# Early loading of the first two output-projection weight blocks during the last part of attention

A Trainium2 kernel in raw Bass, reviewed for correctness before it was run.

## The reference

~~~python
import math
import jax, jax.numpy as jnp
from jax import lax
import numpy as np
D_MODEL = 1024
BATCH = 1
SEQ = 1024
DEPTH = 1
DEC_BATCH = 1
DEC_SEQ = 512
PAST_LEN = 128
D_FF = 2816
N_HEADS_A = 8
N_KV_A = 2
HEAD_DIM_A = 64
GROUP_A = N_HEADS_A // N_KV_A
WINDOW = 128
BLOCK = 128
N_HEADS_B = 8
Q_LORA = 256
KV_LORA = 128
NOPE_B = 64
ROPE_B = 32
QK_DIM_B = NOPE_B + ROPE_B
V_DIM_B = 64
ROPE_THETA = 10000.0
EPS = 1e-6
A_Q = N_HEADS_A * HEAD_DIM_A
A_KV = N_KV_A * HEAD_DIM_A
IN_WIDTH = A_Q + 2 * A_KV + Q_LORA + KV_LORA + ROPE_B
MIX_WIDTH = N_HEADS_A * HEAD_DIM_A + N_HEADS_B * V_DIM_B
N_MOD = 9
kernel_name = "hymba_swa_mla_macaron_adaln_encoder"
def rmsnorm(x, g):
    xf = x.astype(jnp.float32)
    y = xf * lax.rsqrt(jnp.mean(xf * xf, axis=-1, keepdims=True) + EPS)
    return (y * g.astype(jnp.float32)).astype(x.dtype)
def modulate(h, shift, scale):
    return h * (1 + scale[:, None, :]) + shift[:, None, :]
def rope(x):
    S, d = x.shape[1], x.shape[-1]
    pos = jnp.arange(S, dtype=jnp.float32)
    inv = ROPE_THETA ** (-jnp.arange(0, d, 2, dtype=jnp.float32) / d)
    ang = pos[:, None] * inv[None, :]
    cos = jnp.cos(ang)[None, :, None, :]
    sin = jnp.sin(ang)[None, :, None, :]
    xf = x.astype(jnp.float32)
    x1, x2 = xf[..., : d // 2], xf[..., d // 2:]
    out = jnp.concatenate([x1 * cos - x2 * sin, x2 * cos + x1 * sin], axis=-1)
    return out.astype(x.dtype)
def swiglu(h, wg, wu, wd):
    return (jax.nn.silu(h @ wg) * (h @ wu)) @ wd
def window_attention(q, k, v, sink):
    B, S, H, d = q.shape
    nb = S // BLOCK
    qb = q.reshape(B, nb, BLOCK, N_KV_A, GROUP_A, d)
    pad = ((0, 0), (BLOCK, BLOCK), (0, 0), (0, 0))
    kp = jnp.pad(k, pad).reshape(B, nb + 2, BLOCK, N_KV_A, d)
    vp = jnp.pad(v, pad).reshape(B, nb + 2, BLOCK, N_KV_A, d)
    kw = jnp.concatenate([kp[:, :-2], kp[:, 1:-1], kp[:, 2:]], axis=2)
    vw = jnp.concatenate([vp[:, :-2], vp[:, 1:-1], vp[:, 2:]], axis=2)
    s = jnp.einsum('bnqhgd,bnjhd->bnhgqj', qb, kw).astype(jnp.float32) / math.sqrt(d)
    qi = jnp.arange(BLOCK)[:, None]
    kj = jnp.arange(3 * BLOCK)[None, :]
    band = jnp.abs(kj - BLOCK - qi) <= WINDOW
    kpos = jnp.arange(nb)[:, None] * BLOCK + jnp.arange(3 * BLOCK)[None, :] - BLOCK
    inside = (kpos >= 0) & (kpos < S)
    mask = band[None, :, :] & inside[:, None, :]
    s = jnp.where(mask[None, :, None, None, :, :], s, -1e30)
    sk = sink.astype(jnp.float32).reshape(N_KV_A, GROUP_A)[None, None, :, :, None, None]
    m = jnp.maximum(jnp.max(s, axis=-1, keepdims=True), sk)
    p = jnp.exp(s - m)
    p = p / (jnp.sum(p, axis=-1, keepdims=True) + jnp.exp(sk - m))
    o = jnp.einsum('bnhgqj,bnjhd->bnqhgd', p.astype(v.dtype), vw)
    return o.reshape(B, S, H * d)
def dense_attention(q, k, v):
    B, S, H, dq = q.shape
    nb = S // BLOCK
    qb = q.reshape(B, nb, BLOCK, H, dq).transpose(1, 0, 2, 3, 4)
    scale = 1.0 / math.sqrt(dq)
    def one(qblk):
        s = jnp.einsum('bqhd,bkhd->bhqk', qblk, k).astype(jnp.float32) * scale
        p = jax.nn.softmax(s, axis=-1)
        return jnp.einsum('bhqk,bkhd->bqhd', p.astype(v.dtype), v)
    o = lax.map(one, qb)
    return o.transpose(1, 0, 2, 3, 4).reshape(B, S, H * v.shape[-1])
def token_mixing(h, w_in, swa_q_norm, swa_k_norm, swa_sink, mla_q_lora_norm, mla_w_uq,
                 mla_kv_lora_norm, mla_w_ukv, mla_q_norm, mla_k_norm, w_out):
    B, S, _ = h.shape
    z = h @ w_in
    cuts = np.cumsum([A_Q, A_KV, A_KV, Q_LORA, KV_LORA]).tolist()
    qa, ka, va, cq, ckv, kr = jnp.split(z, cuts, axis=-1)
    qa = rope(rmsnorm(qa.reshape(B, S, N_HEADS_A, HEAD_DIM_A), swa_q_norm))
    ka = rope(rmsnorm(ka.reshape(B, S, N_KV_A, HEAD_DIM_A), swa_k_norm))
    va = va.reshape(B, S, N_KV_A, HEAD_DIM_A)
    oa = window_attention(qa, ka, va, swa_sink)
    qb = (rmsnorm(cq, mla_q_lora_norm) @ mla_w_uq).reshape(B, S, N_HEADS_B, QK_DIM_B)
    kv = (rmsnorm(ckv, mla_kv_lora_norm) @ mla_w_ukv).reshape(B, S, N_HEADS_B, NOPE_B + V_DIM_B)
    k_nope, vb = kv[..., :NOPE_B], kv[..., NOPE_B:]
    k_rope = jnp.broadcast_to(kr[:, :, None, :], (B, S, N_HEADS_B, ROPE_B))
    kb = jnp.concatenate([k_nope, k_rope], axis=-1)
    qb = rmsnorm(qb, mla_q_norm)
    kb = rmsnorm(kb, mla_k_norm)
    qb = jnp.concatenate([qb[..., :NOPE_B], rope(qb[..., NOPE_B:])], axis=-1)
    kb = jnp.concatenate([kb[..., :NOPE_B], rope(kb[..., NOPE_B:])], axis=-1)
    ob = dense_attention(qb, kb, vb)
    return jnp.concatenate([oa, ob], axis=-1) @ w_out
def setup_inputs(seed: int = 0) -> dict:
    key = jax.random.key(seed)
    ks = jax.random.split(key, 32)
    f32 = jnp.float32
    def nrm(k, shape, std):
        return jax.random.normal(k, shape, f32) * std
    def gain(k, dim):
        return 1.0 + 0.02 * jax.random.normal(k, (DEPTH, dim), f32)
    L = DEPTH
    return {
        "x_prompt": nrm(ks[0], (BATCH, SEQ, D_MODEL), 1.0),
        "x_sample": nrm(ks[1], (DEC_BATCH, DEC_SEQ, D_MODEL), 1.0),
        "c_prompt": nrm(ks[2], (BATCH, D_MODEL), 1.0),
        "c_sample": nrm(ks[3], (DEC_BATCH, D_MODEL), 1.0),
        "ada_w": nrm(ks[4], (L, D_MODEL, N_MOD * D_MODEL), D_MODEL ** -0.5),
        "ada_b": nrm(ks[5], (L, N_MOD * D_MODEL), 0.02),
        "ffn1_norm": gain(ks[6], D_MODEL),
        "ffn1_wg": nrm(ks[7], (L, D_MODEL, D_FF), D_MODEL ** -0.5),
        "ffn1_wu": nrm(ks[8], (L, D_MODEL, D_FF), D_MODEL ** -0.5),
        "ffn1_wd": nrm(ks[9], (L, D_FF, D_MODEL), D_FF ** -0.5),
        "mix_norm": gain(ks[10], D_MODEL),
        "w_in": nrm(ks[11], (L, D_MODEL, IN_WIDTH), D_MODEL ** -0.5),
        "swa_q_norm": gain(ks[12], HEAD_DIM_A),
        "swa_k_norm": gain(ks[13], HEAD_DIM_A),
        "swa_sink": nrm(ks[14], (L, N_HEADS_A), 0.5),
        "mla_q_lora_norm": gain(ks[15], Q_LORA),
        "mla_w_uq": nrm(ks[16], (L, Q_LORA, N_HEADS_B * QK_DIM_B), Q_LORA ** -0.5),
        "mla_kv_lora_norm": gain(ks[17], KV_LORA),
        "mla_w_ukv": nrm(ks[18], (L, KV_LORA, N_HEADS_B * (NOPE_B + V_DIM_B)), KV_LORA ** -0.5),
        "mla_q_norm": gain(ks[19], QK_DIM_B),
        "mla_k_norm": gain(ks[20], QK_DIM_B),
        "w_out": nrm(ks[21], (L, MIX_WIDTH, D_MODEL), MIX_WIDTH ** -0.5),
        "ffn2_norm": gain(ks[22], D_MODEL),
        "ffn2_wg": nrm(ks[23], (L, D_MODEL, D_FF), D_MODEL ** -0.5),
        "ffn2_wu": nrm(ks[24], (L, D_MODEL, D_FF), D_MODEL ** -0.5),
        "ffn2_wd": nrm(ks[25], (L, D_FF, D_MODEL), D_FF ** -0.5),
        "final_norm": gain(ks[26], D_MODEL),
    }
def reference(x_prompt, x_sample, c_prompt, c_sample, ada_w, ada_b, ffn1_norm, ffn1_wg, ffn1_wu,
              ffn1_wd, mix_norm, w_in, swa_q_norm, swa_k_norm, swa_sink, mla_q_lora_norm, mla_w_uq,
              mla_kv_lora_norm, mla_w_ukv, mla_q_norm, mla_k_norm, w_out, ffn2_norm, ffn2_wg,
              ffn2_wu, ffn2_wd, final_norm):
    def trunk(x, c):
        for l in range(DEPTH):
            mod = jax.nn.silu(c) @ ada_w[l] + ada_b[l]
            sh1, sc1, g1, sh2, sc2, g2, sh3, sc3, g3 = jnp.split(mod, N_MOD, axis=-1)
            h = modulate(rmsnorm(x, ffn1_norm[l]), sh1, sc1)
            x = x + 0.5 * g1[:, None, :] * swiglu(h, ffn1_wg[l], ffn1_wu[l], ffn1_wd[l])
            h = modulate(rmsnorm(x, mix_norm[l]), sh2, sc2)
            y = token_mixing(h, w_in[l], swa_q_norm[l], swa_k_norm[l], swa_sink[l],
                             mla_q_lora_norm[l], mla_w_uq[l], mla_kv_lora_norm[l], mla_w_ukv[l],
                             mla_q_norm[l], mla_k_norm[l], w_out[l])
            x = x + g2[:, None, :] * y
            h = modulate(rmsnorm(x, ffn2_norm[l]), sh3, sc3)
            x = x + 0.5 * g3[:, None, :] * swiglu(h, ffn2_wg[l], ffn2_wu[l], ffn2_wd[l])
            x = rmsnorm(x, final_norm[l])
        return x
    y_prompt = trunk(x_prompt, c_prompt)
    y_sample = trunk(x_sample, c_sample)
    return (y_prompt, y_sample)
_drawn_inputs = setup_inputs
def setup_inputs(seed=0):
    import zlib
    import numpy as np
    out = dict(_drawn_inputs(seed))
    spreads = {}
    factors = {'ffn1_norm': 6.682,
     'mix_norm': 8.0,
     'swa_q_norm': 8.0,
     'swa_k_norm': 8.0,
     'swa_sink': 8.0,
     'mla_q_lora_norm': 8.0,
     'mla_kv_lora_norm': 8.0,
     'mla_q_norm': 8.0,
     'mla_k_norm': 8.0,
     'ffn2_norm': 7.522,
     'final_norm': 2.823}
    for name, (base, spread) in spreads.items():
        noise = np.random.default_rng([zlib.crc32(name.encode()), seed]).standard_normal(out[name].shape)
        drawn = base * np.exp(spread * noise) if base else spread * noise
        out[name] = __import__('jax').numpy.asarray(drawn.astype(out[name].dtype))
    for name, factor in factors.items():
        out[name] = (out[name] * factor).astype(out[name].dtype)
    return out
~~~

## The kernel before

This version passed the check below.

Parts that the change does not touch are left out, as marked.

~~~python
from contextlib import ExitStack
import concourse.bass as bass
import numpy as np
from concourse import mybir
F32 = mybir.dt.float32
F32R = mybir.dt.float32r
BF16 = mybir.dt.bfloat16
ALU = mybir.AluOpType
ACT = mybir.ActivationFunctionType
AX_X = mybir.AxisListType.X
P = 128
D = 1024
KD = D // P
S_PROMPT, S_SAMPLE = 1024, 512
TOK = S_PROMPT + S_SAMPLE
CH = 512
NCH = TOK // CH
NT = TOK // P
TPC = CH // P
F = 2816
FT = F // P
N_MOD = 9
NJ = N_MOD * KD
EPS = 1e-6
HA, KVA, DA = 8, 2, 64
HB, NOPE, ROPE, VB = 8, 64, 32, 64
QKB = NOPE + ROPE
QL, KVL = 256, 128
W_IN = HA * DA + 2 * KVA * DA + QL + KVL + ROPE
SH1, SC1, G1, SH2, SC2, G2, SH3, SC3, G3 = range(N_MOD)
ROW_G = NJ
ROW_QL = ROW_G + 3 * KD
ROW_KVL = ROW_QL + QL // P
ROW_QN = ROW_KVL + 1
ROW_KN = ROW_QN + 1
ROW_C = ROW_KN + 1
NROW = ROW_C + 2 * KD
QR, MR = 4, 6
ER, HR = 3, 4
PV_LAG = 3
VHL = 2 * VB + 2
AR = 3
ADA_FIRST = 3 * KD
ADA_ITS = 8
ADA_PER = (NJ - ADA_FIRST) // ADA_ITS
ADA_AT = 10
QB = 32
ADA_N = KD + 2
def build(nc, io):
    with ExitStack() as ctx:
        def sem(name):
            return ctx.enter_context(nc.semaphore(name))
        def sb(scope, name, shape, dt=F32):
            return scope.enter_context(nc.sbuf_tensor(name, shape, dt))
        PS = ctx.enter_context(nc.psum_tensor("PS", [P, 8, 512], F32))
# ... lines 56 to 63 left out
        with ExitStack() as sX:
            XT_r = sb(sX, "XT_r", [P, KD, TOK], F32R)
        XT = sb(ctx, "XT", [P, KD, TOK])
        def placed(offset, items):
            with ExitStack() as e:
                if offset:
                    e.enter_context(nc.sbuf_tensor(f"pad_{items[0][0]}", [P, offset // 4], F32))
                return [e.enter_context(nc.sbuf_tensor(name, shape, dt)) for name, shape, dt in items]
        HW = 2 * KD * TOK * 4
        s0 = ExitStack()
        ada_w_sb = sb(s0, "ada_w_sb", [P, 2, KD, NCH, CH])
        s0.close()
        sH = ExitStack()
        H_hi = sb(sH, "H_hi", [P, KD, TOK], F32R)
        H_lo = sb(sH, "H_lo", [P, KD, TOK], F32R)
        s1 = ExitStack()
        XR = 4
        x_in = sb(s1, "x_in", [P, XR, D])
        s1.close()
        sW = ExitStack()
        W_hi = sb(sW, "W_hi", [P, 3, KD * P], F32R)
        W_lo = sb(sW, "W_lo", [P, 3, KD * P], F32R)
        raw = sb(sW, "raw", [P, 2, KD * P])
        ada_r = sb(sW, "ada_r", [P, AR, 2, P])
        ada_acc = sb(sW, "ada_acc", [P, 2, 2, P])
        s3 = ExitStack()
        hid_hi = sb(s3, "hid_hi", [P, 2, TOK], F32R)
        s3t = ExitStack()
        hid_g = sb(s3t, "hid_g", [P, 2, TOK])
        s3t.close()
        hid_lo = sb(s3, "hid_lo", [P, 2, TOK], F32R)
        s3.close()
        sW.close()
        sA = ExitStack()
        q_ring = sb(sA, "q_ring", [P, QR, 2, CH], F32R)
        k_hi = sb(sA, "k_hi", [P, 2 * S_PROMPT], F32R)
        k_lo = sb(sA, "k_lo", [P, 2 * S_PROMPT], F32R)
        vv = sb(sA, "vv", [P, 2, S_PROMPT // P, 2, VHL], F32R)
        acc = sb(sA, "acc", [P, 2, CH])
        o_sb = sb(sA, "o_sb", [P, 2 * CH])
        sA.close()
        sH.close()
        sS = ExitStack()
        sb(sS, "o_swa_hi", [P, KD // 2, TOK], F32R)
        swa_ka = sb(sS, "swa_ka", [P, NT, KVA, P], F32R)
        swa_kb = sb(sS, "swa_kb", [P, NT, KVA, P], F32R)
        sb(sS, "o_swa_lo", [P, KD // 2, TOK], F32R)
        swa_v = sb(sS, "swa_v", [P, NT, KVA, DA + 2], F32R)
        q_swa = sb(sS, "q_swa", [P, QR, 2, CH], F32R)
        sS.close()
        mask3, = placed(HW + 24576, [("mask3", [P, 3, P], F32)])
        mbuf, esink, rden, mask, ident16, sink = placed(HW + 58560, [
            ("mbuf", [P, MR, QKB + 8], F32), ("esink", [P, MR, 4], F32), ("rden", [P, 2, 4], F32),
            ("mask", [P, 2, P], BF16), ("ident16", [P, P], BF16), ("sink", [P, HA], F32)])
        uq_hi, uq_lo, ukv_hi, ukv_lo, win_hi, win_lo = placed(0, [
            ("uq_hi", [P, 2, HB * QKB], F32R), ("uq_lo", [P, 2, HB * QKB], F32R),
            ("ukv_hi", [P, HB * (NOPE + VB)], F32R), ("ukv_lo", [P, HB * (NOPE + VB)], F32R),
            ("win_hi", [P, KD, W_IN], F32R), ("win_lo", [P, KD, W_IN], F32R)])
        uq_in, = placed(6144, [("uq_in", [P, 2, HB * QKB], F32)])
        ukv_in, = placed(16384, [("ukv_in", [P, HB * (NOPE + VB)], F32)])
        win_in, krr, st, krs, kr_t, kr_r = placed(58368, [
            ("win_in", [P, KD, W_IN], F32), ("krr", [P, NT, ROPE], F32), ("st", [P, 32], F32), ("krs", [P, 16], F32),
            ("kr_t", [P, ROPE], F32), ("kr_r", [P, ROPE], F32)])
        ada_row, = placed(HW + 32768, [("ada_row", [2, 2, CH], F32)])
        rstd, = placed(HW + 39936, [("rstd", [P, NCH, CH], F32)])
        x_sq, = placed(HW + 50176, [("x_sq", [P, 4, CH], F32)])
        xn2, = placed(HW + 32768, [("xn2", [P, 2, CH], F32)])
        xn, rows = placed(HW + 56320, [("xn", [P, 2, CH], F32), ("rows", [P, P], F32)])
        x_junk, = placed(HW + 46080, [("x_junk", [P, 2, D], F32)])
        diag, = placed(HW + 56320, [("diag", [P, 2 * TPC, P], F32)])
        x_stat, = placed(HW + 60928, [("x_stat", [P, NT, 2], F32)])
        YR = 4
        y_sb, y_sq, fgain = placed(0, [("y_sb", [P, YR, D], F32), ("y_sq", [P, 2, D], F32), ("fgain", [P, D], F32)])
        y_st, = placed(HW + 24576, [("y_st", [P, NT, 2], F32)])
        hn, qT_st, ht_hi, kT_st = placed(HW, [
            ("hn", [P, KD, P], F32), ("qT_st", [QKB, 2, HB, P], F32R), ("ht_hi", [P, KD, P], F32R),
            ("kT_st", [QKB, 2, HB, P], F32R)])
        rstd_m, gw_a, gw_b, rope_in, ropeb_in, tab_a, tab_bk, tab_bq, cT_hi, cT_lo = placed(HW + 24576, [
            ("rstd_m", [P, TOK], F32), ("gw_a", [P, 2, 2, DA], F32), ("gw_b", [P, 2, 2, ROPE], F32),
            ("rope_in", [P, 2 * DA + 2 * ROPE], F32), ("ropeb_in", [P, 2 * ROPE], F32),
            ("tab_a", [P, 2, 2, DA], F32), ("tab_bk", [P, 2, ROPE], F32), ("tab_bq", [P, 2, ROPE], F32),
            ("cT_hi", [P, 3, P], F32R), ("cT_lo", [P, 3, P], F32R)])
        z_sb, z_sq, sw_hl, qb_sb, kb_sb = placed(HW + 37888, [
            ("z_sb", [P, W_IN], F32), ("z_sq", [P, 5 * P], F32), ("sw_hl", [P, 2, 5 * P], F32R),
            ("qb_sb", [P, HB, QKB], F32), ("kb_sb", [P, HB, QKB], F32)])
        ht_lo, = placed(HW + 58560, [("ht_lo", [P, KD, P], F32R)])
        m_sq = kb_sb
        vb_hl, vb_out = XT_r[:, :, 0:VHL], XT_r[:, :, 0:VHL].bitcast(F32)
        def spare(k, i, at=XT_r):
            return at[:, k, CH + i * CH:CH + (i + 1) * CH]
        def e_slot(i):
            return spare(4 + i % ER // 2, i % ER % 2, XT)
        def p_hi(i):
            return spare(i % HR // 2, i % 2)
        def p_lo(i):
            return spare(2 + i % HR // 2, i % 2)
        def swa_raw(t0, t1, g, at=XT):
            return at[:, 6 + g, CH + t0 * DA:CH + t1 * DA].rearrange("p (t c) -> p t c", c=DA)
        x_sqm, = placed(HW + 37888, [("x_sqm", [P, 2, 2, TOK], F32)])
        x_sqw = placed(HW, [("x_sqw0", [P, 2, CH], F32)]) + placed(HW + 12288, [("x_sqw1", [P, 2, CH], F32)])
        fold, ada_part = placed(HW + 62464, [("fold", [P, QB], F32), ("ada_part", [P, ADA_PER, 2, P // QB], F32)])
        x_sqa, = placed(HW + 34816, [("x_sqa", [P, CH], F32)])
        scr_sw = nc.dram_tensor("scr_sw", (NT, P, 2, 5 * P), F32, kind="Internal").ap()
        scr_va = nc.dram_tensor("scr_va", (NT, P, KVA * DA), F32, kind="Internal").ap()
        scr_qb = nc.dram_tensor("scr_qb", (2, QKB, HB, TOK), F32, kind="Internal").ap()
        scr_kb = nc.dram_tensor("scr_kb", (2, QKB, HB, TOK), F32, kind="Internal").ap()
        scr_vb = nc.dram_tensor("scr_vb", (NT, P, HB * VHL), F32, kind="Internal").ap()
        scr_xt = nc.dram_tensor("scr_xt", (P, KD, TOK), F32, kind="Internal").ap()
# ... lines 172 to 175 left out
        N_MW = len(mix_pieces)
        Z_COLS = ((0, 512), (512, 768), (768, W_IN))
# ... lines 178 to 225 left out
        class Steps:
            made = []
            def __init__(self, owner, name, *steps):
                self.sem, self.steps, self.owner, self.i = sem(name), steps, owner, 0
                Steps.made.append(self)
            def at(self, tile, step):
                return tile * len(self.steps) + (4 * len(self.steps) + self.steps.index(step) + 1)
            def tick(self, step):
                assert self.steps[self.i % len(self.steps)] == step, (step, self.i)
                self.i += 1
                return self.sem, 1
        def start_counts(eng, owner):
            for s in Steps.made:
                if s.owner == owner:
                    eng.sem_inc(s.sem, 4 * len(s.steps))
        pL = Steps("pe", "pe_latent", "latent_T")
        pZ = Steps("pe", "pe_proj", "z")
# ... lines 243 to 262 left out
        pair_chain = sem("pair_chain")
        scores_done, exps_done, pv_done = sem("scores_done"), sem("exps_done"), sem("pv_done")
        acc_kept, out_back = sem("acc_kept"), sem("out_back")
        den_chain, rden_ready, o_scaled = sem("den_chain"), sem("rden_ready"), sem("o_scaled")
# ... lines 267 to 280 left out
        k_rows = sem("k_rows")
        xt_kept, xt_front, xt_back = sem("xt_kept"), sem("xt_front"), sem("xt_back")
        swa_v_ready = sem("swa_v_ready")
        p_hi_done, p_lo_done = sem("p_hi_done"), sem("p_lo_done")
        wo_landed = [sem(f"wo_landed{i}") for i in range(2)]
        wo_hi, wo_ready, wo_done, wo_added = sem("wo_hi"), sem("wo_ready"), sem("wo_done"), sem("wo_added")
        y_turned, y_scaled, y_summed = sem("y_turned"), sem("y_scaled"), sem("y_summed")
        y_root, y_rstd, fgain_landed = sem("y_root"), sem("y_rstd"), sem("fgain_landed")
        y_written = [sem(f"y_written{i}") for i in range(YR)]
        block = ctx.enter_context(nc.Block())
        RS, WS, DS = 2, 3, 2
        NPAIR = FT // 2
        UNITS = 6
        PER_FFN = NPAIR * UNITS
        STEPS = NCH * 4 + NCH * KD
# ... lines 296 to 332 left out
        def ffn_loads(sp, f):
# ... lines 334 to 336 left out
            def body(it, ada):
                for n in range(UNITS):
# ... lines 339 to 342 left out
                    else:
                        src = wd[bass.ds((it * 2 + n - 4) * P, P), :]
                        dst = raw[:, n % RS, :]
                    sp.dma_start(dst, src).then_inc(raw_landed[n % RS], 16)
                    if n == 1 and f == 0 and isinstance(it, int) and it == 0:
                        for b in range(4, 6):
# ... lines 349 to 352 left out
        def ffn_split_hi(act, f, it, n):
            act.wait_ge(raw_landed[n % RS], (it * (UNITS // RS) + (f * PER_FFN + n - n % RS) // RS + 1) * 16)
            act.wait_ge(ffn_steps, pair_start(f, it - 1) + 4 * NCH if n == 0 else
                        pair_start(f, it) if n < 3 else gu_step(f, it, n - 3, NCH - 1))
            act.activation(W_hi[:, n % WS, :], raw[:, n % RS, :], ACT.Copy).then_inc(w_hi_ready, 1)
        def ada_sum(dve, it, r):
            for k in range(KD):
# ... lines 360 to 379 left out
        def ffn_split_lo(pool, f):
            base = f * PER_FFN
            def body(it, ada):
                for n in range(UNITS):
                    pool.wait_ge(w_hi_ready, it * UNITS + (base + n + 1))
                    pool.tensor_tensor(W_lo[:, n % WS, :], raw[:, n % RS, :], W_hi[:, n % WS, :].bitcast(F32),
                                       ALU.subtract).then_inc(w_ready, 1)
            ffn_rounds(pool, f, body)
        def three_pass(pe, out, w_hi, w_lo, m_hi, m_lo, first, last):
# ... lines 389 to 398 left out
        def ffn_pe(pe, f):
            def body(it, ada):
                for n, c in gu_order(f, it):
                    t, role = n // 2, n % 2
                    pe.wait_ge(w_ready, it * UNITS + (f * PER_FFN + n + 1 + RS))
                    if n == 0:
                        pe.wait_ge(h_ready, (f * NCH + c + 2) * KD)
# ... lines 406 to 421 left out
                for t in range(2):
                    pe.wait_ge(w_ready, it * UNITS + (f * PER_FFN + 5 + t + RS))
                if ada:
                    pe.wait_ge(ada_mod_kept, it)
# ... lines 426 to 449 left out
        def hid_high(act, f, it, t, c):
            i = t * NCH + c
            act.wait_ge(prod_done, it * 6 + (f * FT * NCH + i + 1 + 3))
            if i == 0:
                act.wait_ge(ffn_steps, pair_start(f, it))
            act.activation(hid_hi[:, t, c * CH:(c + 1) * CH], PS[:, 3 + c, :], ACT.Copy).then_inc(hid_hi_done, 1)
        def ffn_act(act, f):
            def body(it, ada):
# ... lines 458 to 492 left out
        def ffn_dve(dve, f):
            g = 2 * f
            def body(it, ada):
                for t in range(2):
                    for r in range(3 * t, 3 * t + 3) if ada else ():
                        ada_sum(dve, it, r)
                    for c in range(NCH):
# ... lines 500 to 505 left out
                        dve.tensor_tensor(hid_lo[:, t, col], PS[:, 3 + c, :], hid_hi[:, t, col].bitcast(F32),
                                          ALU.subtract).then_inc(hid_ready, 1)
                        if ada and i == NCH + 1:
                            ada_mods(dve, it)
# ... lines 510 to 547 left out
        NPP = KD // 2
# ... lines 549 to 560 left out
        def sums_act(act, b, c, span=(0, KD)):
            i, col = b * NCH + c, slice(c * CH, (c + 1) * CH)
            for j in range(*span):
# ... lines 564 to 573 left out
                else:
                    act.wait_ge(sq_used, i * NPP + j // 2 + 1)
                act.activation(sq_slot(i, j), XT[:, k, col], ACT.Square).then_inc(sq_ready, 1)
        def pair_up(eng, b, c, half=None):
            i = b * NCH + c
# ... lines 579 to 611 left out
        def apply_dve_first(dve, c):
            col = slice(c * CH, (c + 1) * CH)
            dve.wait_ge(rstd_ready, c + 1)
            for k in range(KD + 1):
                if k < KD:
                    dve.wait_ge(h_ready, (c + 1) * KD + max(k - 1, 0))
                    dve.scalar_tensor_tensor(out=xn[:, k % 2, :], in0=XT[:, k, col],
                                             scalar=hscale[:, 0, k, c:c + 1], in1=rstd[:, c, :],
                                             op0=ALU.mult, op1=ALU.mult).then_inc(xn_ready, 1)
                if k > 0:
                    j = k - 1
                    dve.wait_ge(hi_ready, c * KD + (j + 1))
                    dve.scalar_tensor_tensor(out=H_lo[:, j, col], in0=xn[:, j % 2, :],
                                             scalar=mod[:, SH1 * KD + j, c:c + 1], in1=H_hi[:, j, col].bitcast(F32),
                                             op0=ALU.add, op1=ALU.subtract).then_inc(h_ready, 1)
        def apply_dve(dve, f, c, span=(0, KD + 1)):
            i, col = f * NCH + c, slice(c * CH, (c + 1) * CH)
            if span[0] == 0:
                dve.wait_ge(rstd_ready, 2 * f * NCH + c + 1)
            for k in range(*span):
                if k < KD:
                    dve.wait_ge(h_ready, (i + 1) * KD + max(k - 1, 0))
                    dve.scalar_tensor_tensor(out=xn2[:, k % 2, :], in0=XT[:, k, col],
                                             scalar=hscale[:, 2 * f, k, c:c + 1], in1=rstd[:, c, :],
                                             op0=ALU.mult, op1=ALU.mult).then_inc(xn_ready, 1)
                if k > 0:
                    j = k - 1
                    dve.wait_ge(hi_ready, (NCH + c) * KD + (j + 1))
                    dve.scalar_tensor_tensor(out=H_lo[:, j, col], in0=xn2[:, j % 2, :],
                                             scalar=mod[:, (SH1, SH3)[f] * KD + j, c:c + 1],
                                             in1=H_hi[:, j, col].bitcast(F32),
                                             op0=ALU.add, op1=ALU.subtract).then_inc(h_ready, 1)
        ada_src = io["ada_w"][0].rearrange("(k p) n -> p k n", p=P)
        def ada_home(b):
# ... lines 646 to 701 left out
        def start_pe(pe):
            pe.sem_inc(x_turned, 2)
            pe.sem_inc(sq_used, 2)
            pe.sem_inc(ffn_steps, STEPS)
            pe.wait_ge(rows_landed, 16 * len(row_plan))
            pe.wait_ge(consts_landed, 16)
            pe.transpose(PS[:, 4, 0:NROW], rows[0:NROW, :], ident[0:NROW, 0:NROW]).then_inc(par_psum, 1)
# ... lines 709 to 738 left out
        def spread_act(act, c):
            act.wait_ge(sq_used, 2 + (c + 1) * TPC)
            act.activation(rstd[:, c, :], PS[:, 6, :], ACT.Copy).then_inc(rstd_ready, 1)
        def ada_keep(act, b):
            act.wait_ge(ada_used, b + 1)
            if b >= 2:
                act.wait_ge(ada_turned, b - 1)
            act.activation(ada_row[:, b % 2, :], PS[0:2, ada_bank(b), :], ACT.Copy).then_inc(ada_kept, 1)
        def start_act(act):
            act.sem_inc(x_kept_s, 2)
# ... lines 749 to 841 left out
        def mix_weight_hi(act, pieces):
            for i in pieces:
                act.wait_ge(mw_landed[i // 2], 32)
                act.activation(mix_pieces[i][2], mix_pieces[i][1], ACT.Copy).then_inc(mw_hi_ready, 1)
        def mix_weight_lo(pool):
            for i, (_, raw_, hi, lo) in enumerate(mix_pieces):
                pool.wait_ge(mw_hi_ready, i + 1)
                pool.tensor_tensor(lo, raw_, hi.bitcast(F32), ALU.subtract).then_inc(mw_ready, 1)
        def tok(u):
            return bass.ds(u * P, P)
        def chunk_of(u):
            return bass.ds(u // TPC, 1)
        Z_PARTS = ((0, 3), (3, 6), (6, KD))
# ... lines 855 to 912 left out
        def act_h_hi(act, u):
            act.wait_ge(aN.sem, aN.at(u, "h"))
            act.wait_ge(pZ.sem, pZ.at(u - 1, "z"))
            act.activation(ht_hi[:, :, :], hn[:, :, :], ACT.Copy).then_inc(*aN.tick("h_hi"))
        def act_z1(act, u):
            act.wait_ge(pZ.sem, pZ.at(u, "z"))
# ... lines 919 to 951 left out
        def act_m(act, u):
# ... lines 953 to 962 left out
            act.wait_ge(xt_kept, 16)
            act.activation(vb_hl[:, :, 0:VB], kv[:, :, NOPE:NOPE + VB], ACT.Copy).then_inc(*aM.tick("v_copied"))
        def act_m_roots(act, u):
            kv = PS[:, up_banks(u)[1]:up_banks(u)[1] + 2, :].rearrange("p b (h c) -> p (b h) c", c=NOPE + VB)
# ... lines 967 to 1024 left out
        def dve_s(dve, u):
            dve.wait_ge(aS.sem, aS.at(u, "swT"))
            dve.tensor_tensor(sw_hl[:, 1, :], PS[:, 4:6, :].rearrange("p b c -> p (b c)")[:, 0:5 * P],
                              sw_hl[:, 0, :].bitcast(F32), ALU.subtract).then_inc(*vS.tick("sw_lo"))
        def dve_l(dve, u):
            dve.wait_ge(aL.sem, aL.at(u, "cT_hi"))
# ... lines 1031 to 1050 left out
        def dve_m_norm(dve, u):
# ... lines 1052 to 1058 left out
            dve.tensor_tensor(vb_hl[:, :, VB + 2:VHL], kv[:, :, NOPE:NOPE + VB], vb_hl[:, :, 0:VB].bitcast(F32),
                              ALU.subtract).then_inc(*vM.tick("v_lo"))
            dve.wait_ge(aM.sem, aM.at(u, "k_square"))
            dve.tensor_reduce(st[:, 24:32], m_sq[:, :, 0:NOPE], AX_X, ALU.add).then_inc(*vM.tick("k_red"))
# ... lines 1063 to 1076 left out
        def dve_t(dve, u):
            for i, (name, lo, st_, row, written) in enumerate((("qT", "q_lo", qT_st, ROW_QN, mq_written),
# ... lines 1079 to 1081 left out
                dve.scalar_tensor_tensor(out=st_[:, 1, :, :].rearrange("p (b h) t -> p b (h t)", b=2),
                                         in0=PS[0:QKB, turn_bank(u) + 2 * i:turn_bank(u) + 2 * i + 2, :], scalar=par[0:QKB, row:row + 1],
                                         in1=hi.bitcast(F32), op0=ALU.mult, op1=ALU.subtract).then_inc(*vT.tick(lo))
        def pool_x(pool, u):
            static = isinstance(u, int)
# ... lines 1087 to 1151 left out
        def keep(sp, t0, t1):
            sp.dma_start(scr_xt[:, :, t0 * P:t1 * P], XT[:, :, t0 * P:t1 * P]).then_inc(xt_kept, 16)
        def sp_keep(sp, u):
            if isinstance(u, int) and u < 2:
# ... lines 1156 to 1231 left out
        def mix_dma(sp):
            sp.wait_ge(w_ready, PER_FFN + RS)
            gain = {"a": (DA, ("swa_q_norm", "swa_k_norm"), gw_a, 0), "b": (ROPE, ("mla_q_norm", "mla_k_norm"), gw_b, NOPE)}
            for d, names, dst, c0 in gain.values():
# ... lines 1236 to 1243 left out
        VW = DA + 2
        SWA_PARTS = ((0, 4), (4, NT - 1), (NT - 1, NT))
# ... lines 1246 to 1265 left out
        N_SWA = len(units)
# ... lines 1267 to 1270 left out
        NU = len(units)
# ... lines 1272 to 1281 left out
        N_ALL = len(steps) + 11
# ... lines 1283 to 1339 left out
        def pe_scores(pe, un, t):
# ... lines 1341 to 1355 left out
            else:
# ... lines 1357 to 1359 left out
                mm = pe.matmul(out, k_lo[0:QKB, c:c + P], un.q[0:QKB, un.slot, 0, :], start=False, stop=True)
            mm.then_inc(scores_done, 1)
        def pe_values(pe, un, t):
            i = first_step[un.u] + t
# ... lines 1364 to 1376 left out
            pe.matmul(PS[0:VB, 4, :], v_lo, p_hi(i), start=False, stop=False)
            pe.matmul(PS[0:VW, 4, :], v_hi, p_lo(i), start=False, stop=last).then_inc(pv_done, 1)
        def pe_back(pe, un):
            pe.wait_ge(acc_kept, un.u + 1)
# ... lines 1381 to 1426 left out
        def act_max_row(act, un):
            act.wait_ge(m_turned, un.u + 1)
            r, which = (DA, 1) if un.swa else (QKB, 0)
            act.activation(un.q[r:r + 1, un.slot, which, :], PS[r:r + 1, 6, :], ACT.Copy, scale=-1.0).then_inc(m_row, 1)
        def act_sink(act, un):
            if un.swa:
# ... lines 1433 to 1440 left out
        def act_exp(act, un, t):
            i = first_step[un.u] + t
            act.wait_ge(scores_done, i + 1)
            if i >= ER:
                act.wait_ge(p_lo_done, i - ER + 1)
            act.activation(e_slot(i), PS[:, 2 + i % 2, :], ACT.Exp).then_inc(exps_done, 1)
        def act_p_hi(act, i):
            act.wait_ge(exps_done, i + 1)
            if i >= HR:
                act.wait_ge(pv_done, i - HR + 1)
            act.activation(p_hi(i), e_slot(i), ACT.Copy).then_inc(p_hi_done, 1)
        def o_place(h, un):
            if un.swa:
# ... lines 1454 to 1456 left out
        def act_turn(act, un):
            if un.u in turn_no:
                act.wait_ge(o_turned, turn_no[un.u] + 1)
                dst, src = o_place(H_hi, un)
                act.activation(dst, src, ACT.Copy).then_inc(o_hi_done, 1)
        def act_acc(act, un):
            act.wait_ge(pv_done, last_step[un.u] + 1)
            if un.u >= 2:
                act.wait_ge(out_back, un.u - 1)
            act.activation(acc[0:VW, un.rd, :], PS[0:VW, 4, :], ACT.Copy).then_inc(acc_kept, 1)
        def attention_act(act):
            act_max_row(act, units[0])
# ... lines 1469 to 1472 left out
            for i in range(N_ALL):
                if i < len(steps):
                    un, t = steps[i]
                    act_exp(act, un, t)
                    if t == 0 and un.u + 1 < NU:
                        act_max_row(act, units[un.u + 1])
                for v in units:
                    if i == last_step[v.u] + PV_LAG:
                        act_acc(act, v)
                if i < len(steps):
                    act_p_hi(act, i)
                    if t == un.nk - 1 and un.u + 2 < NU:
# ... lines 1485 to 1490 left out
        def dve_max(dve, un, piece):
# ... lines 1492 to 1496 left out
            if not un.swa:
                dve.tensor_reduce(m[:, piece:piece + 1], PS[:, 0:un.nk // 4, :].rearrange("p b c -> p (b c)"), AX_X,
                                  ALU.max).then_inc(reds_done, 1)
                return
            j0 = max_bank(un, piece)
            dve.tensor_reduce(m[:, 2 * piece:2 * piece + 2], PS[:, j0:j0 + 2, 0:un.nk * P], AX_X, ALU.max).then_inc(reds_done, 1)
            if piece == 1:
                m = m.rearrange("p (e j) -> p e j", e=2)
                sk = sink[:, 4 * un.group:4 * un.group + 4].rearrange("p (j e) -> p e j", e=2)
                dve.wait_ge(reds_done, a + 1)
                dve.tensor_tensor(m.bitcast(F32R), m, sk, ALU.max).then_inc(pair_chain, 1)
                dve.wait_ge(pair_chain, un.u + 1)
                dve.tensor_tensor(esink[:, un.m_slot, :].rearrange("p (e j) -> p e j", e=2), sk, m, ALU.subtract) \
                   .then_inc(m_placed, 1)
        def dve_scale(dve, un):
# ... lines 1512 to 1534 left out
        def dve_turn(dve, un):
            if un.u == 0:
                dve.wait_ge(vb_written, 16 * (NT + 1))
            if un.u in turn_no:
                dve.wait_ge(o_hi_done, turn_no[un.u] + 1)
                dst, src = o_place(H_lo, un)
                hi, _ = o_place(H_hi, un)
                dve.tensor_tensor(dst, src, hi.bitcast(F32), ALU.subtract).then_inc(o_lo_done, 1)
        def attention_dve(dve):
            dve.wait_ge(att_set, 3)
# ... lines 1545 to 1559 left out
        KB_AT = (0, 2, 28)
        def attention_pool(pool):
# ... lines 1562 to 1574 left out
            swa_v_split(pool, 0)
            for i, (un, t) in enumerate(steps):
                if i == KB_AT[1]:
                    swa_v_split(pool, 1)
# ... lines 1579 to 1581 left out
                if i >= HR:
                    pool.wait_ge(pv_done, i - HR + 1)
                pool.tensor_tensor(p_lo(i), e_slot(i), p_hi(i).bitcast(F32), ALU.subtract).then_inc(p_lo_done, 1)
        def swa_v_split(pool, no):
            t0, t1 = SWA_PARTS[no]
# ... lines 1587 to 1591 left out
            for g in range(KVA):
                raw_ = swa_raw(t0, t1, g)
                i = pool.tensor_tensor(swa_raw(t0, t1, g, XT_r), raw_, swa_v[:, t0:t1, g, 0:DA].bitcast(F32), ALU.subtract)
            i.then_inc(swa_v_ready, 1)
        def swa_tiles(sp, part):
# ... lines 1597 to 1615 left out
        def load_q(sp, un):
            if un.u >= QR and units[un.u - QR].swa == un.swa:
                sp.wait_ge(scores_done, last_step[un.u - QR] + 1)
            if un.swa:
                c = 2 * un.group * P
# ... lines 1621 to 1629 left out
        def attention_loads(sp):
# ... lines 1631 to 1635 left out
            def load_k(seq, head):
                first, n = seqs[seq]
                if seq == 0 and head >= 2:
                    sp.wait_ge(scores_done, last_step[unit_of(0, head - 2, 1).u] + 1)
                if seq == 1 and head < 4:
                    sp.wait_ge(scores_done, last_step[unit_of(0, 6 + head // 2, 1).u] + 1)
                if seq == 1 and head >= 4:
                    sp.wait_ge(scores_done, last_step[unit_of(1, head - 4, 0).u] + 1)
                c, slot = k_cols(seq, head), k_slot(seq, head)
                for dst, i in ((k_hi, 0), (k_lo, 1)):
                    sp.dma_start(dst[0:QKB, c:c + n * P].bitcast(F32),
                                 scr_kb[i, :, head, first * P:(first + n) * P]).then_inc(k_landed[slot], 16)
            def load_v(seq, pair):
                first, n = seqs[seq]
                job = seq * (HB // 2) + pair
                if job >= 2:
                    before = (seq, pair - 2) if pair >= 2 else (0, pair + 2)
                    sp.wait_ge(pv_done, last_step[unit_of(before[0], 2 * before[1] + 1, seqs[before[0]][1] // TPC - 1).u] + 1)
                sp.dma_start(vv[:, job % 2, 0:n, :, :].rearrange("p t e c -> p t (e c)").bitcast(F32),
                             scr_vb[first:first + n, :, pair * 2 * VHL:(pair + 1) * 2 * VHL]
                             .rearrange("t p c -> p t c")).then_inc(v_landed[job % 2], 16)
            for un in units:
                if un.u + QR < NU:
                    load_q(sp, units[un.u + QR])
                if un.u == 2 * QR:
                    sp.wait_ge(mq_written, 32 * (NT + 1))
                    sp.wait_ge(mk_written, 32 * (NT + 1))
                    sp.wait_ge(vb_written, 16 * (NT + 1))
                    sp.wait_ge(ones_rows, 2)
                    load_k(0, 0)
                if un.u == 2 * QR + 2:
                    load_v(0, 0)
                if un.u == 2 * QR + 4:
                    load_k(0, 1)
                if un.u == N_SWA:
                    load_v(0, 1)
                if un.u == N_SWA + 2:
                    sp.dma_start(XT[:, :, 0:2 * P], scr_xt[:, :, 0:2 * P]).then_inc(xt_front, 16)
                if not un.swa and un.seq == 0 and un.part == 1:
                    if un.head + 2 < HB:
                        load_k(0, un.head + 2)
                    else:
                        load_k(1, 2 * (un.head - 6))
                        load_k(1, 2 * (un.head - 6) + 1)
                if not un.swa and un.seq == 1 and un.head + 4 < HB:
                    load_k(1, un.head + 4)
                if not un.swa and un.seq == 0 and un.part == 0 and un.e == 0 and un.head >= 2:
                    load_v(*((0, un.head // 2 + 1) if un.head // 2 + 1 < 4 else (1, 0)))
                if not un.swa and un.seq == 1 and un.e == 0 and un.head // 2 + 1 < 4:
                    load_v(1, un.head // 2 + 1)
        WOB = 4
        def wo_loads(sp):
            wo = io["w_out"][0].rearrange("(k p) n -> p k n", p=P)
            sp.wait_ge(scores_done, len(steps))
            for i in range(NCH * KD):
                m = i % KD
                if i >= RS:
                    sp.wait_ge(wo_ready, i - RS + 1)
                sp.dma_start(raw[:, i % RS, :].rearrange("p (k m) -> p k m", k=KD), wo[:, :, m * P:(m + 1) * P]) \
                  .then_inc(wo_landed[i % RS], 16)
                if 1 <= i <= KD:
                    if i == 1:
                        sp.wait_ge(pv_done, len(steps))
                    sp.dma_start(XT[:, i - 1, CH:TOK], scr_xt[:, i - 1, CH:TOK]).then_inc(xt_back, 16)
        def wo_split_hi(act, i):
            act.wait_ge(wo_landed[i % RS], 16 * (i // RS + 1))
            if i >= WS:
                act.wait_ge(wo_done, i - WS + 1)
            act.activation(W_hi[:, i % WS, :], raw[:, i % RS, :], ACT.Copy).then_inc(wo_hi, 1)
        def wo_split_lo(pool, i):
            pool.wait_ge(wo_hi, i + 1)
            pool.tensor_tensor(W_lo[:, i % WS, :], raw[:, i % RS, :], W_hi[:, i % WS, :].bitcast(F32), ALU.subtract) \
                .then_inc(wo_ready, 1)
        def wo_act(act):
            for i in range(NCH * KD):
                wo_split_hi(act, i)
                c, m = i // KD, i % KD
                if m == 0 and c >= 2:
                    for k in (6, 7):
                        apply_act(act, 1, c - 2, k)
                if m == 2 and c >= 1:
                    sums_act(act, 2, c - 1, (4, KD))
                if m == 5 and c >= 1:
                    root_act(act, 2, c - 1)
                if m == 6:
                    sums_act(act, 2, c, (0, 4))
                if m >= 6 and c >= 1:
                    for k in range(3 * (m - 6), 3 * (m - 5)):
                        apply_act(act, 1, c - 1, k)
            for n, span in enumerate(((4, 6), (6, KD), ())):
                act.wait_ge(wo_done, NCH * KD - WS + n + 1)
                ffn_split_hi(act, 1, 0, n)
                if n == 0:
                    for k in (6, 7):
                        apply_act(act, 1, NCH - 2, k)
                if span:
                    sums_act(act, 2, NCH - 1, span)
            root_act(act, 2, NCH - 1)
            for k in range(KD):
                apply_act(act, 1, NCH - 1, k)
        def wo_pool(pool):
            for i in range(NCH * KD):
                wo_split_lo(pool, i)
                if i % KD == 6:
                    pair_up(pool, 2, i // KD, 0)
                if i % KD == 2 and i > KD:
                    pair_up(pool, 2, i // KD - 1, 1)
        def wo_pe(pe):
            pe.wait_ge(o_lo_done, len(turns_out))
            pe.wait_ge(exps_done, len(steps))
            for i in range(NCH * KD):
                c, m = i // KD, i % KD
                pe.wait_ge(wo_ready, i + 1)
                if i >= WOB:
                    pe.wait_ge(wo_added, i - WOB + 1)
                for k in range(KD):
                    w, col = slice(k * P, (k + 1) * P), slice(c * CH, (c + 1) * CH)
                    mm = three_pass(pe, PS[:, i % WOB, :], W_hi[:, i % WS, w], W_lo[:, i % WS, w],
                                    H_hi[:, k, col], H_lo[:, k, col], k == 0, k == KD - 1)
                mm.then_inc(wo_done, 1)
# ... lines 1756 to 1759 left out
        def wo_dve(dve):
            for i in range(NCH * KD):
# ... lines 1762 to 1772 left out
                if c == 1:
                    dve.wait_ge(xt_back, 16 * (m + 1))
                xt = XT[:, m, c * CH:(c + 1) * CH]
                dve.scalar_tensor_tensor(out=xt, in0=PS[:, i % WOB, :], scalar=hgate[:, 1, m, c:c + 1], in1=xt,
                                         op0=ALU.mult, op1=ALU.add).then_inc(wo_added, 1)
# ... lines 1778 to 1782 left out
        def y_turn(pe, t):
# ... lines 1784 to 1786 left out
            for k in range(KD):
                mm = pe.transpose(PS[:, y_bank(t) + k // 4, (k % 4) * P:(k % 4 + 1) * P], XT[:, k, t * P:(t + 1) * P],
                                  ident[:, :])
            mm.then_inc(y_turned, 1)
# ... lines 1791 to 1865 left out
        def _(pool):
            start_counts(pool, "pool")
            pool.sem_inc(w_ready, RS)
            pool.sem_inc(sq_paired, NCH * NPP)
            ffn_split_lo(pool, 0)
# ... lines 1871 to 1875 left out
INPUTS = ["x_prompt", "x_sample", "c_prompt", "c_sample", "ada_w", "ada_b", "ffn1_norm", "ffn1_wg", "ffn1_wu",
# ... lines 1877 to 1893 left out
def kernel(**inputs):
# ... lines 1895 to 1898 left out
    def given(name, a):
        arrays[f"in_{name}"] = a
        io[name] = nc.dram_tensor(f"in_{name}", a.shape, mybir.dt.from_np(a.dtype), kind="ExternalInput").ap()
# ... lines 1902 to 1905 left out
    for name, s in (("y_prompt", S_PROMPT), ("y_sample", S_SAMPLE)):
        io[name] = nc.dram_tensor(f"out_{name}", (1, s, D), F32, kind="ExternalOutput").ap()
# ... lines 1908 to 1911 left out
~~~

## The change

The output projection streams `w_out` in 128-column blocks through the two-slot `raw` ring, which shares SBUF with `k_lo` and so cannot be filled until the last attention scores are computed. The change gives the first two blocks homes of their own, `wo_in0` and `wo_in1`, in the halves of the `vv` slots that the shorter sample sequence leaves unused. They are loaded once the prompt sequence's value products are finished, so the weight split and the first projection matmuls need not wait for a load after attention. The remaining blocks use `raw` as before, and the restores of `XT` move to the iterations from `RS` on.

~~~diff
--- before.py
+++ after.py
@@ -110,8 +110,10 @@
         sb(sS, "o_swa_lo", [P, KD // 2, TOK], F32R)
         swa_v = sb(sS, "swa_v", [P, NT, KVA, DA + 2], F32R)
         q_swa = sb(sS, "q_swa", [P, QR, 2, CH], F32R)
         sS.close()
+        wo_in0, = placed(HW + 36928, [("wo_in0", [P, D], F32)])
+        wo_in1, = placed(HW + 45248, [("wo_in1", [P, D], F32)])
         mask3, = placed(HW + 24576, [("mask3", [P, 3, P], F32)])
         mbuf, esink, rden, mask, ident16, sink = placed(HW + 58560, [
             ("mbuf", [P, MR, QKB + 8], F32), ("esink", [P, MR, 4], F32), ("rden", [P, 2, 4], F32),
             ("mask", [P, 2, P], BF16), ("ident16", [P, P], BF16), ("sink", [P, HA], F32)])
@@ -1683,29 +1685,35 @@
                     load_v(*((0, un.head // 2 + 1) if un.head // 2 + 1 < 4 else (1, 0)))
                 if not un.swa and un.seq == 1 and un.e == 0 and un.head // 2 + 1 < 4:
                     load_v(1, un.head // 2 + 1)
         WOB = 4
+        def wo_raw(i):
+            if i < RS:
+                return (wo_in0, wo_in1)[i][:, :]
+            return raw[:, i % RS, :]
         def wo_loads(sp):
             wo = io["w_out"][0].rearrange("(k p) n -> p k n", p=P)
-            sp.wait_ge(scores_done, len(steps))
+            sp.wait_ge(pv_done, max(last_step[un.u] for un in units if un.seq == 0) + 1)
             for i in range(NCH * KD):
                 m = i % KD
-                if i >= RS:
+                if i == RS:
+                    sp.wait_ge(scores_done, len(steps))
+                if i >= 2 * RS:
                     sp.wait_ge(wo_ready, i - RS + 1)
-                sp.dma_start(raw[:, i % RS, :].rearrange("p (k m) -> p k m", k=KD), wo[:, :, m * P:(m + 1) * P]) \
+                sp.dma_start(wo_raw(i).rearrange("p (k m) -> p k m", k=KD), wo[:, :, m * P:(m + 1) * P]) \
                   .then_inc(wo_landed[i % RS], 16)
-                if 1 <= i <= KD:
-                    if i == 1:
+                if RS <= i < RS + KD:
+                    if i == RS:
                         sp.wait_ge(pv_done, len(steps))
-                    sp.dma_start(XT[:, i - 1, CH:TOK], scr_xt[:, i - 1, CH:TOK]).then_inc(xt_back, 16)
+                    sp.dma_start(XT[:, i - RS, CH:TOK], scr_xt[:, i - RS, CH:TOK]).then_inc(xt_back, 16)
         def wo_split_hi(act, i):
             act.wait_ge(wo_landed[i % RS], 16 * (i // RS + 1))
             if i >= WS:
                 act.wait_ge(wo_done, i - WS + 1)
-            act.activation(W_hi[:, i % WS, :], raw[:, i % RS, :], ACT.Copy).then_inc(wo_hi, 1)
+            act.activation(W_hi[:, i % WS, :], wo_raw(i), ACT.Copy).then_inc(wo_hi, 1)
         def wo_split_lo(pool, i):
             pool.wait_ge(wo_hi, i + 1)
-            pool.tensor_tensor(W_lo[:, i % WS, :], raw[:, i % RS, :], W_hi[:, i % WS, :].bitcast(F32), ALU.subtract) \
+            pool.tensor_tensor(W_lo[:, i % WS, :], wo_raw(i), W_hi[:, i % WS, :].bitcast(F32), ALU.subtract) \
                 .then_inc(wo_ready, 1)
         def wo_act(act):
             for i in range(NCH * KD):
                 wo_split_hi(act, i)
~~~

## The check

The check is the build for the chip, then a run in the instruction-level simulator with its race detector on. The run must end, and the outputs must be finite and agree with the reference within bounds. The ways it can end:

A. it passes
B. a data race: two accesses to the same memory (SBUF, PSUM or DRAM) that nothing orders, a PSUM bank conflict among them
C. a semaphore race: a wait that different increments can meet, or an increment or clear that is not ordered with a wait and can change what the wait sees
D. deadlock or hang: instructions wait on each other for ever, whether the build finds the cycle, the simulator stops, or the run times out
E. NaN or inf turns up in an output or on the way
F. wrong values: finite, but they differ from the reference by more than the check allows
G. a read of memory that was never written or still holds another tile's data, or an access out of bounds
H. the build refuses the kernel: no space, an operand or instruction that the hardware rules do not allow, or a check of the builder such as low-precision accumulation
I. the chip stops the program with an error

## The review, before the run

**Placement (greatest risk).** Offsets are bytes per partition from `HW`.
- `q_ring` takes 0–16384, `k_hi` runs to 24576, `k_lo` to 32768, and `vv` takes 32768–49408.
- One `vv` slot is 8·2·130·4 = 8320 bytes, so slot 0 is 32768–41088 and slot 1 is 41088–49408.
- The sample sequence has n = 4, and `load_v` writes only `vv[:, job % 2, 0:n, :, :]`, which is 4160 bytes. Live bytes are therefore 32768–36928 and 41088–45248.
- `wo_in0` is 36928–41024 and `wo_in1` is 45248–49344. Both start exactly where the live part ends and stay inside their slot.
- `acc` (from 49408), `o_sb` and `mbuf` (58560) are clear.

**Prompt values against the new DMA.** SP waits `pv_done` for the largest `last_step` of `un.seq == 0`, plus one. `pv_done` rises once per step on PE, and `load_v` uses the same formula. Every prompt read of tiles 4–7 is finished by then. The earlier `vv` loads are ordered too, because PE consumed them.

**Later users of these bytes.** `rstd` is 39936–46080 and overlaps both blocks. `root_act(act, 2, 0)` writes it at i = 13. By then ACT has waited `wo_done`, PE had waited `wo_ready`, and Pool's reads of blocks 0 and 1 are finished. If the squares live in `x_sqm`, the first write is at i = 6, after `wo_done` ≥ 4, so that is ordered too. `xn2` ends at 36864.

**A lost ordering.** Previously `wo_landed` for block 0 implied that all scores were done, and this protected `q_ring` and `k_hi` from the `W_hi` and `W_lo` writes. It no longer does. ACT itself waits `scores_done` up to `len(steps)` in its last `act_exp`, and `wo_act` follows in ACT's program. Pool's `W_lo` write waits `wo_hi`, so it inherits that order.

**The `raw` ring.** Blocks 2 and 3 follow `sp.wait_ge(scores_done, len(steps))`, which clears `k_lo`. From i = 4 the wait is `wo_ready` ≥ i−1, meaning block i−2, the previous user of the slot, has been split. ACT and Pool both go through `wo_raw(i)`, so each reads the buffer that was filled.

**`wo_landed` counts.** Blocks alternate and thresholds are 16·(i//RS+1), unchanged. The new point is that block 2 is issued without a wait that proves block 0 landed, yet both raise `wo_landed[0]`. The Trainium skill's DMA page warns that DMAs sharing a semaphore in flight can fill each other's counts. This is the place that deserves the least trust. Two things speak against a failure:
- Both DMAs are on SP's queue, and several attention units separate them.
- The passing version already has this form. Eight `xt_back` DMAs on SP, none waiting for an earlier one to land, are consumed by `dve.wait_ge(xt_back, 16 * (m + 1))`.

**`XT` restore.** Iterations 2–9 restore `k = i - RS`, which is 0–7, all eight. The first waits `pv_done` for all steps, so the e and p slots in `XT` are dead. DVE needs row m at step 8+m. SP issues it at iteration m+2, which needs at most `wo_ready` ≥ m+1, so there is no cycle with the `WOB` = 4 window.

**Hang.** All attention loads are already issued when `wo_loads` starts, if SP calls it after `attention_loads` as expected. Neither `pv_done` nor `scores_done` then depends on a later SP instruction.

**Build.** The names are new. The `placed` calls come after `sS.close()`, at the same base as `mask3`. The DMA writes all 8·128 columns, so nothing uninitialised is read. One unseen point is that the generator reads `un.seq` on sliding-window units too, while other uses guard it with `not un.swa`. If those units have a `seq`, they come earlier and leave the maximum unchanged. If not, tracing fails.

**PSUM and numerics.** Banks, matmul order and the hi/lo split are unchanged. `wo_pe` still waits `o_lo_done` and `exps_done`.

Chances: A 85%, B 4%, C 5%, D 1%, E 0.5%, F 1%, G 0.5%, H 3%, I 0%.

Forecast: A.

## The result

The version failed with a semaphore race.

~~~text
SemaphoreRace: Activation (I-12452) waits for semaphore $238 wo_landed0 >= 16, which can be met by SP (I-796) (incremented it to 16) and also by SP (I-799) (incremented it to 32): on hardware the wait may pass after either.
~~~

## The repair

A later version passed the same check. Against the failing version:

~~~diff
--- before.py
+++ after.py
@@ -1691,20 +1691,20 @@
                 return (wo_in0, wo_in1)[i][:, :]
             return raw[:, i % RS, :]
         def wo_loads(sp):
             wo = io["w_out"][0].rearrange("(k p) n -> p k n", p=P)
             sp.wait_ge(pv_done, max(last_step[un.u] for un in units if un.seq == 0) + 1)
             for i in range(NCH * KD):
                 m = i % KD
                 if i == RS:
                     sp.wait_ge(scores_done, len(steps))
-                if i >= 2 * RS:
-                    sp.wait_ge(wo_ready, i - RS + 1)
+                if i >= RS:
+                    sp.wait_ge(wo_hi if i < 2 * RS else wo_ready, i - RS + 1)
                 sp.dma_start(wo_raw(i).rearrange("p (k m) -> p k m", k=KD), wo[:, :, m * P:(m + 1) * P]) \
                   .then_inc(wo_landed[i % RS], 16)
                 if RS <= i < RS + KD:
                     if i == RS:
                         sp.wait_ge(pv_done, len(steps))
                     sp.dma_start(XT[:, i - RS, CH:TOK], scr_xt[:, i - RS, CH:TOK]).then_inc(xt_back, 16)
         def wo_split_hi(act, i):
             act.wait_ge(wo_landed[i % RS], 16 * (i // RS + 1))
             if i >= WS:
~~~

## Why

**The fault.** `wo_landed` has `RS` = 2 semaphores, and block i raises `wo_landed[i % RS]` by 16. Blocks 0 and 2 therefore raise the same semaphore, to 16 and then to 32. ACT's wait for block 0 is `act.wait_ge(wo_landed[i % RS], 16 * (i // RS + 1))`, which with i = 0 is `wo_landed0 >= 16`. By those counts the message names block 0's wait on ACT, block 0's load (to 16) and block 2's load (to 32).

Such a wait is met by that one increment alone if the increment to 32 cannot come before ACT has passed it. The earlier version had that order through one line: `if i >= RS:` with `sp.wait_ge(wo_ready, i - RS + 1)`. For block 2 this is `wo_ready >= 1`. Pool raises `wo_ready` after waiting `wo_hi >= 1`, and ACT raises `wo_hi` with the copy that follows its own wait. The line reads as a buffer-reuse wait, but it also kept the semaphore one round at a time.

The change moved the condition to `if i >= 2 * RS:`. As data that looks right: blocks 0 and 1 sit in `wo_in0` and `wo_in1`, so blocks 2 and 3 overwrite nothing that is still to be split. The semaphore, however, is still chosen by `i % RS`. The only wait left between blocks 0 and 2 is `sp.wait_ge(scores_done, len(steps))`, whose semaphore PE raises. It says nothing about ACT having passed its wait for block 0.

After that event SP can issue block 2 at once, while ACT's loop `for i in range(N_ALL)` runs 11 trips past the last step. ACT may thus reach its wait with the semaphore at 16, at 32, or in between.

Block 3 has the same gap on `wo_landed[1]`. The message shows only one pair; that the second would also be reported is not run.

**The repair.** Its two changed lines are the whole cure: `if i >= RS:` and `sp.wait_ge(wo_hi if i < 2 * RS else wo_ready, i - RS + 1)`. Block 2 now waits for `wo_hi >= 1` and block 3 for `wo_hi >= 2`. Each is raised by ACT's copy of the block that used the semaphore before, so ACT has passed its wait before SP can raise the semaphore again. This is a true order, not a silencing of the check.

`wo_hi` is enough for these two because block 2 goes to `raw` and Pool may still be reading `wo_in0`. From block 4 on the slot of `raw` is reused, so `wo_ready` stays. There is no cycle: ACT's first two copies wait only for blocks 0 and 1, which SP issued earlier, and `i >= WS` does not yet hold.

The new placements, the `pv_done` wait, the `scores_done` wait and the shift of the `XT` restores stand unchanged in the version that passed. They were not the cause.

**Not settled.** Why the checker accepts the eight `xt_back` loads, which also share one semaphore, is not stated. One difference lies in the code: DVE's wait for row m comes at projection step 8 + m, whose block SP issued after that row's restore. Issue order alone does not prove that a row has landed. The cost of the repair in time is not shown.

## On a chip

Harm is possible on a chip: the Trainium skill's page "DMA: Bandwidth & Descriptors" says that with two DMAs in flight on one semaphore, the later one's early engine completions can fill the count while part of the earlier data is still stale, as was observed on trn2. Here ACT could then split a partly old `wo_in0` and give wrong sums. Block 0 can be issued well before block 2, and then this would take a very late landing, but no wait in the code excludes it; no chip run is shown.

## The review in hindsight

The review found the exact place and then chose another letter. It wrote "block 2 is issued without a wait that proves block 0 landed, yet both raise `wo_landed[0]`", called it the place deserving least trust, and left C at 5%.

Two steps went wrong. "Both DMAs are on SP's queue, and several attention units separate them" offers issue order and elapsed time as if they were an order. The page it had just cited says that completion is not ordered by the issuing queue.

"The passing version already has this form" was taken from `xt_back` without comparing the waiters. DVE's wait for row m follows a projection step whose block SP issued after that row. ACT's wait for block 0 has nothing of the kind behind it.

The diff itself held the answer. The removed `if i >= RS:` had made block 2 wait for `wo_ready >= 1`, which follows ACT's wait on block 0. Asking what ordered the increment to 32 after that wait, before and after the change, finds a chain before and none after.

The review's placement, `raw` reuse and `XT` analyses are borne out: the placements and the `XT` lines stand in the version that passed, and from block 4 on so does the `wo_ready` wait.

## What to carry to other kernels

When a buffer gets its own memory and a reuse wait is dropped, check the semaphore separately from the bytes: the same wait may have kept two DMAs from raising one semaphore before its consumer had passed. For each wait at 16·n that is the waiter's only proof that its DMA has landed, find the chain by which the increment to 16·(n+1) is issued only after that wait has passed or after that DMA has landed. A shared queue or a long gap in time is not such a chain. A wait on something the consumer raises after passing its own wait, here `wo_hi`, restores it.
